# A change to a kernel

A Trainium2 kernel in raw Bass. Each change is traced through the code before it is run; then its result is given, and at the end why.

## The inputs

From the reference program:

~~~python
D_MODEL = 1024
BATCH = 1
SEQ = 256
DEPTH = 1
HG_HEADS = 4
HG_KDIM = 128
HG_VDIM = 128
HG_F = HG_HEADS * HG_KDIM
HG_V = HG_HEADS * HG_VDIM
HG_CHUNK = 64
MLA_HEADS = 8
MLA_NOPE = 64
MLA_ROPE = 32
MLA_VDIM = 64
MLA_QK = MLA_NOPE + MLA_ROPE
MLA_Q_RANK = 256
MLA_KV_RANK = 128
ATTN_BLOCK = 128
ROPE_THETA = 10000.0
N_GROUPS = 8
EXPERTS_PER_GROUP = 8
N_EXPERTS = N_GROUPS * EXPERTS_PER_GROUP
TOP_K = 2
D_EXPERT = 256
MOE_BLOCK = 128
PLE_DIM = 256
EPS = 1e-6
IN_WIDTHS = (HG_F, HG_F, HG_F, HG_V, HG_V, MLA_Q_RANK, MLA_KV_RANK, MLA_ROPE, D_MODEL, D_MODEL)
D_IN = HG_F * 3 + HG_V * 2 + MLA_Q_RANK + MLA_KV_RANK + MLA_ROPE + 2 * D_MODEL
GRID_W = 64
CTX_LEN = 256
CONV_W = 1024
CONV_K = 3
N_HEADS = 16
HEAD_DIM = 64
ATTN_W = N_HEADS * HEAD_DIM
WIN_ROWS_MAX = 8
WIN_COLS = 16
ROPE_BASE = 10000.0
N_BRANCH = 2
IN_SIZES = [CONV_W] * 4 + [ATTN_W] * 4 + [D_MODEL] * N_BRANCH
IN_COLS = sum(IN_SIZES)
K_OFF = 4 * CONV_W + ATTN_W
V_END = 4 * CONV_W + 3 * ATTN_W
def setup_inputs(seed=0):
    out = dict(first_inputs(seed))
    for name, value in second_inputs(seed + 1).items():
        if name != "x":
            out[name + "_2"] = value
    return out
def setup_inputs(seed=0):
    import zlib
    import numpy as np
    out = dict(_drawn_inputs(seed))
    spreads = {}
    factors = {'mla_qa_norm': 3.095,
     'mla_kva_norm': 3.132,
     'q_norm': 4.651,
     'k_norm': 4.314,
     'b_rg': 13.382,
     'b_re': 24.449,
     'conv_b_2': 8.0,
     'rpb_2': 31.596,
     'hg_lb': 3.985,
     'ln_ple': 4.85,
     'b_mod_2': 3.412,
     'post_g_2': 3.894}
    for name, (base, spread) in spreads.items():
        noise = np.random.default_rng([zlib.crc32(name.encode()), seed]).standard_normal(out[name].shape)
        drawn = base * np.exp(spread * noise) if base else spread * noise
        out[name] = __import__('jax').numpy.asarray(drawn.astype(out[name].dtype))
    for name, factor in factors.items():
        out[name] = (out[name] * factor).astype(out[name].dtype)
    return out
~~~

## The kernel

This version passes the check below. Parts that the changes do not touch are left out, as marked.

~~~python
from contextlib import ExitStack
import numpy as np
import concourse.bass as bass
from concourse import mybir
F32 = mybir.dt.float32
I32 = mybir.dt.int32
U8 = mybir.dt.uint8
ALU = mybir.AluOpType
ACT = mybir.ActivationFunctionType
AX_X = mybir.AxisListType.X
P = 128
T = 256
TT = T // P
D = 1024
DK = D // P
EPS = 1e-6
GH, GK = 4, 128
F_FLOOR = float(np.exp(-20.0))
MH, NOPE, ROPE, VD = 8, 64, 32, 64
QK = NOPE + ROPE
QR, KVR = 256, 128
NG, EPG = 8, 8
FE = 256
SLOT = 64
ROUNDS = (T - NG) // SLOT + NG
COL_Q, COL_FF, COL_FB, COL_V, COL_OG = 0, 512, 1024, 1536, 2048
COL_CQ, COL_CKV, COL_GA, COL_GB = 2560, 2816, 2976, 4000
H2, HD = 16, 64
# ... lines 29 to 31 left out
LEVELS = [128, 64, 32, 16, 8, "base_fwd", "base_bwd", "diag"]
# ... lines 33 to 35 left out
for _name, _n in (("pre_g_2", 8), ("b_mod_2", 16), ("conv_w_2", 24), ("conv_b_2", 8), ("c_2", 8), ("c_ctx_2", 8),
                  ("ln_mix", 8), ("ln_ple", 8), ("mla_qa_norm", 2), ("mla_kva_norm", 1), ("hg_lb", 16)):
    VEC_ROWS[_name] = (_at, _n)
# ... lines 39 to 45 stand in the diff
NCONST = _at
def constants():
    c = np.zeros((P, NCONST), np.float32)
    def put(name, value):
        a, n = CONST_COLS[name]
        c[:, a:a + n] = value
    i = np.arange(P)
# ... lines 53 to 65 stand in the diff
    d = np.arange(P) % HD
# ... lines 67 to 73 stand in the diff
    inside = (kc[None, :] >= start[:, None]) & (kc[None, :] < start[:, None] + WIN)
    put("winmask", np.where(inside, 0.0, -1e30))
    put("invfreq", 10000.0 ** (-np.arange(16, dtype=np.float32) / np.float32(16)))
    put("iota_slot", np.arange(P) % SLOT)
# ... lines 78 to 90 left out
def build(nc, a, out):
    with ExitStack() as ctx:
        sems = {}
        def S(name):
            if name not in sems:
                sems[name] = ctx.enter_context(nc.semaphore(name))
            return sems[name]
        def sb(name, shape, dt=F32):
            return ctx.enter_context(nc.sbuf_tensor(name, shape, dt))
        ring = sb("ring", [P, RING, 2048])
        X = sb("X", [P, TT, D])
        HN = sb("HN", [P, TT, D])
        HT = sb("HT", [P, DK, T])
# ... lines 104 to 112 left out
        PG = sb("PG", [P, D])
        POSI = sb("POSI", [P, TT], I32)
        SM = sb("SM", [P, 1200])
        RT = sb("RT", [P, 16], I32)
# ... lines 117 to 138 left out
        def const(name):
            at, n = CONST_COLS[name]
            return CST[:, at:at + n]
        def vec(name, k=0, n=1):
            at = VEC_ROWS[name][0] + k
            return VEC[:, at:at + n]
        def over(ap, *shape):
            return ap.to_broadcast([P] + list(shape))
        ident = const("ident")
# ... lines 148 to 152 left out
        GATE = area(7168, 16, T)
# ... lines 154 to 161 left out
        QKM = area(M0 + 3648, 2, TT, MH * QK)
# ... lines 163 to 173 left out
        OTG = area(M0 + 2048, GH, T)
        OTM = area(M0 + 3072, GH, T)
# ... lines 176 to 179 left out
        PTR = area(5632, 2, T)
# ... lines 181 to 195 left out
        PLT = area(10240, DK, T)
        E0 = 3072
        GA = area(E0 + 12304, DK, T)
# ... lines 199 to 207 left out
        RAW = area(E0 + 16400, 2, 512)
# ... lines 209 to 215 left out
        YF = area(E0 + 10256, TT, D)
        MODT = small(16, 2)
        CC = small(DK, 32)
        CSG = small(DK, 2)
        ACOL = small(2, DK)
# ... lines 221 to 231 left out
        MX, NMX, SUM, RSM = small(2, 2), small(2, 2), small(2, 2), small(2, 2)
        NMX2, SUM2, RSM2 = small(4), small(4), small(4)
        GMX, GEXP, GSM, PGR = small(2), small(TT, 8), small(2), small(2)
        VAL, VMX, GOH = small(TT, 8), small(2), small(TT, 8)
        EL, EL2, M1, M2, O1, O2 = small(TT, 8), small(TT, 8), small(2), small(2), small(TT, 8), small(TT, 8)
        DLT, E2W, DEN, W1, W2 = small(2), small(2), small(2), small(2), small(2)
        WT = small(TT, 8)
# ... lines 239 to 243 left out
        B = [ctx.enter_context(nc.psum_tensor(f"bank{i}", [P, 512], F32)) for i in range(8)]
        def wcols(w, c0, n, k=DK):
# ... lines 246 to 249 left out
        def fill(src, name, feature=True, ncols=256):
# ... lines 251 to 279 left out
        NRA = len(results)
# ... lines 281 to 299 left out
        of = {}
# ... lines 301 to 307 left out
        emptied, _n = {}, {"dve": 0, "act": 0}
        for i, r in enumerate(results):
            e = EMPTIER[r[0]]
            _n[e] += 1
            emptied[i] = (e, _n[e])
        def ready_sem(i):
            return ("res_a", i + 1) if i < NRA else ("res_c", i - NRA + 1)
        def wait_result(eng, i):
# ... lines 316 to 321 stand in the diff
            return max((j for j in range(i) if bank_no[j] == bank_no[i]), default=None)
        PAIRS = EPG // 2
# ... lines 324 to 360 left out
        def slot_view(f):
            _, k, n = fills[f]
            return ring[:, slot_of(f), 0:k * n].rearrange("p (k n) -> p k n", k=k)
        EARLY, SMALL = 16 * 12, 16 * 11
        NORMS = ["x", "lat", "ctx", "qk", "o", "hm", "ple", "two", "y"]
        NORMED = [n for n in NORMS if n not in ("ple", "y")]
        TURNS = ["x", "ctx", "hm", "ple", "two"]
        def nth(tag, seq=NORMS):
            return seq.index(tag) + 1
        block = ctx.enter_context(nc.Block())
        @block.sync
        def _(sp):
# ... lines 373 to 381 left out
            def expert_dma(j, g, extra=False):
                kind, e, half = moe_order[j]
                dst = expert_slot(j, extra)
                arrived = S("arr_extra") if extra else S(f"arr_m{moe_slot(j)}")
                if kind == "down":
                    src = a["w2"][0, bass.ds(g * EPG + e, 1), :, :].rearrange("o (c p) n -> p (o c) n", p=P)
                    sp.dma_start(dst.rearrange("p (c n) -> p c n", c=2), src).then_inc(arrived, 16)
                else:
                    name = ("w1", "w3")[half]
                    src = a[name][0, bass.ds(g * EPG + e, 1), :, :].rearrange("o (p k) n -> p (o k) n", p=P)
# ... lines 392 to 416 left out
            rounds = sp.value_load(RT[0:1, 0:1], min_val=4, max_val=ROUNDS)
# ... lines 418 to 423 left out
            for f in range(NA, NA + NC_):
# ... lines 425 to 428 left out
                sp.dma_start(slot_view(f), fills[f][0]).then_inc(S(f"arr_a{slot_of(f)}"), 16)
            for t in range(TT):
                for half in range(2):
                    sp.wait_ge(S("final"), 2 * t + half + 1)
                    c = slice(512 * half, 512 * half + 512)
                    sp.dma_start(out[0, t * P:t * P + P, c], HN[:, t, c]).then_inc(S("stored"), 16)
# ... lines 435 to 438 left out
        def _(pe):
            def wait_bank(i):
# ... lines 441 to 469 stand in the diff
                        mm.then_inc(S("turned"), 1)
            def cols(tile):
                return lambda k, t: tile[:, t, k * P:k * P + P]
            pe.wait_ge(S("early_in"), EARLY)
            pe.wait_ge(S("early_in"), EARLY)
            pe.transpose(B[0][:, 0:NVEC], VROW[0:NVEC, :], ident[0:NVEC, 0:NVEC]).then_inc(S("vec_ps"), 1)
            pe.wait_ge(S("normed"), nth("x", NORMED))
# ... lines 477 to 524 left out
            def gate_product(n=1):
                for _ in range(n):
                    i, part = gate_halves.pop(0)
# ... lines 528 to 580 left out
            for n, lv in enumerate(LEVELS):
# ... lines 582 to 586 left out
                if n >= 3:
                    pe.wait_ge(S("gla_a"), n - 2)
                for st in range(TT):
                    bank = B[GLA_BANKS[n % 3] + st]
                    for h in range(GH):
                        tt = 1 - st if lv == 128 else st
                        q = QT if lv == "diag" else DEC[n % 2][0].rearrange("p (h t) -> p h t", h=GH)
# ... lines 594 to 600 stand in the diff
                if j >= 2:
                    pe.wait_ge(S("cT"), 2 * j - 2)
                for k in (2 * j, 2 * j + 1):
# ... lines 604 to 611 stand in the diff
                        mm = pe.matmul(B[tt][:, h * P:h * P + P], sc, V[:, st, h * P:h * P + P],
                                       start=(st == 0), stop=(st == TT - 1))
            mm.then_inc(S("gla_o_ps"), 1)
            for c in range(GH):
                for t in range(TT):
                    mm = pe.transpose(B[4 + c // 2][:, (c % 2) * T + t * P:(c % 2) * T + t * P + P],
                                      OM[:, t, c * P:c * P + P], ident)
# ... lines 619 to 627 stand in the diff
                    mm = pe.transpose(B[4 + c // 2][:, (c % 2) * T + t * P:(c % 2) * T + t * P + P],
# ... lines 629 to 643 stand in the diff
            for t in range(TT):
# ... lines 645 to 655 left out
            U, ONE = const("ustrict"), const("ones")[:, 0:P]
            pe.matmul(B[5][:, 0:8], U, GOH[:, 0, :], start=True, stop=True)
            pe.matmul(B[5][:, 8:16], ONE, GOH[:, 0, :], start=True, stop=False)
            pe.matmul(B[5][:, 8:16], U, GOH[:, 1, :], start=False, stop=True)
# ... lines 660 to 666 stand in the diff
                if r is FIRST:
# ... lines 668 to 671 left out
                else:
# ... lines 673 to 679 stand in the diff
                        mm = pe.matmul(B[0][:, k * SLOT:k * SLOT + SLOT], HN[:, t, k * P:k * P + P], SEL[:, t, 0:SLOT],
                                       start=(t == 0), stop=(t == TT - 1))
                mm.then_inc(S("gath_ps"), 1)
            def moe_round(r, first=False):
                def at(n, k):
                    return r * n + k
                def up(p):
                    bank = B[3 + p % 2]
                    if p >= 2:
                        pe.wait_ge(S("hid"), at(PAIRS, p - 1))
# ... lines 690 to 723 left out
                def down(p):
                    pe.wait_ge(S("hht"), at(PAIRS, p + 1))
                    for e in range(2):
# ... lines 727 to 729 left out
                        for c in range(2):
                            for half in range(2):
                                mm = pe.matmul(B[5][half * SLOT:half * SLOT + SLOT, :],
                                               HHT[:, p % 2, c, e * SLOT:e * SLOT + SLOT], w[:, c, half * 512:half * 512 + 512],
                                               start=(p == 0 and e == 0 and c == 0),
                                               stop=(p == PAIRS - 1 and e == 1 and c == 1))
                        mm.then_inc(S("moe_used"), 1)
# ... lines 737 to 746 stand in the diff
                for p in range(PAIRS):
                    if p + 2 == PAIRS:
                        pe.wait_ge(S("sel"), at(1, 2))
# ... lines 750 to 756 left out
                pe.wait_ge(S("yy"), at(1, 1))
                pe.wait_ge(S("gath"), at(1, 2))
                for t in range(TT):
                    for half in range(2):
                        rows = slice(half * SLOT, half * SLOT + SLOT)
# ... lines 762 to 772 stand in the diff
            pe.wait_ge(S("ctx_done"), len(CTX))
            pe.wait_ge(S("table"), 1)
# ... lines 775 to 807 stand in the diff
            def scores2(u):
# ... lines 809 to 829 left out
            for u in range(H2):
                if u + 1 < H2:
                    scores2(u + 1)
                if u % 2 == 0:
                    i, part = conv_out[u // 2]
# ... lines 835 to 837 left out
                for n in (2 * u, 2 * u + 1):
# ... lines 839 to 841 left out
                    for kt in range(4):
# ... lines 843 to 858 stand in the diff
        def _(act):
            def sumsq(src, tag):
# ... lines 861 to 863 left out
            def turned(tag, done, gain, dst=HT):
                for k in range(4, 8):
                    if k % 2 == 0:
                        act.wait_ge(S("turned"), 4 * nth(tag, TURNS) - 3 + k // 2)
                    nc.scalar.activation(dst[:, k, :], B[4 + k // 2][:, (k % 2) * T:(k % 2) * T + T], ACT.Copy,
                                         scale=gain(k)).then_inc(S(done), 1)
            for name, (row, n) in VEC_ROWS.items():
                v = a[name]
                if name == "b_mod_2":
                    src = v[0, 0:2048].rearrange("(r p) -> r p", p=P)
                elif name == "conv_w_2":
                    src = v[0].rearrange("k (r p) -> (k r) p", p=P)
                elif name == "hg_lb":
                    src = v.rearrange("d j (r p) -> (d j r) p", p=P)
                elif name == "c_ctx_2":
                    src = v.rearrange("(r p) -> r p", p=P)
                else:
                    src = v[0].rearrange("(r p) -> r p", p=P)
# ... lines 882 to 958 left out
            scale = QK ** -0.5
            def context_turned(j):
                act.wait_ge(S("turned"), 4 * nth("ctx", TURNS) - 3 + j)
                for k in (2 * j, 2 * j + 1):
                    nc.scalar.activation(HT[:, k, :], B[6 + j % 2][:, (k % 2) * T:(k % 2) * T + T], ACT.Identity,
                                         scale=ACOL[:, 1, k:k + 1], bias=MODT[:, k, 1:2]).then_inc(S("cT"), 1)
# ... lines 965 to 969 left out
            def mla_exp(h):
# ... lines 971 to 973 left out
                for t in range(TT):
                    nc.scalar.activation(PR[:, h % 2, t, :], B[4 + h % 2][:, t * T:t * T + T], ACT.Exp, scale=scale,
                                         bias=NMX[:, h % 2, t:t + 1], accum_out=SUM[:, h % 2, t:t + 1])\
# ... lines 977 to 1002 left out
            for n in range(2, len(LEVELS) - 1):
                gla_exp(n)
                if n in (3, 4, 6):
                    gate_copy({3: 5, 4: 6, 6: 7}[n], ACT.Copy)
            act.wait_ge(S("emptied_act"), emptied[of["gate"][-1]][1])
# ... lines 1008 to 1015 stand in the diff
            act.wait_ge(S("acol"), 1)
            context_turned(0)
# ... lines 1018 to 1025 stand in the diff
            act.dma_start(PRAW[:], a["p"][0, 0].rearrange("(t p) d -> p t d", p=P)).then_inc(S("p_in"), 16)
            act.wait_ge(S("emptied_dve"), emptied[of["out"][-1]][1])
            sumsq(X, "hm")
# ... lines 1029 to 1031 left out
            nc.scalar.activation(PTR.rearrange("p a t -> p (a t)"), B[6][:, :], ACT.Copy).then_inc(S("pT"), 1)
            def embedding(n):
                i = of["pp"][n]
                wait_result(act, i)
                nc.scalar.activation(PP[:, :, 256 * n:256 * n + 256], bank_of(i)[:, :].rearrange("p (t c) -> p t c", t=TT),
                                     ACT.Copy).then_inc(S("emptied_act"), 1)
# ... lines 1038 to 1046 left out
            def moe_round(r):
                def at(n, k):
                    return r * n + k
# ... lines 1050 to 1063 left out
                act.wait_ge(S("moe_used"), at(NM, NM))
                nc.scalar.activation(YY, B[5][:, :], ACT.Copy).then_inc(S("yy"), 1)
                if isinstance(r, int) and (r, 3) in CTX_AT:
                    context(CTX_AT[(r, 3)], B[6])
            def context(n, bank):
                act.wait_ge(S("ctx_ps"), n + 1)
                _, kind, c = CTX[n]
                (context_keys if kind == "kc" else context_values)(c, bank).then_inc(S("ctx_done"), 1)
            for r in range(3):
                moe_round(r)
            act.wait_ge(S("table"), 1)
# ... lines 1075 to 1081 stand in the diff
                act.wait_ge(S("ple_x"), n + 1)
                for t in range(TT):
                    ins = nc.scalar.activation(HN[:, t, 256 * n:256 * n + 256], X[:, t, 256 * n:256 * n + 256], ACT.Square,
                                               accum_out=SS2[:, t, n:n + 1])
                return ins
            act.wait_ge(S("sumsq"), nth("ple"))
            for n, i in enumerate(of["ple"]):
# ... lines 1089 to 1091 left out
                if n == 0:
                    act.wait_ge(S("rms"), nth("ple"))
                for t in range(TT):
                    ins = nc.scalar.activation(SG[:, n % 2, t, :], bank_of(i)[:, t * 256:t * 256 + 256], ACT.Sigmoid,
                                               scale=rs["ple"][:, t:t + 1])
                ins.then_inc(S("emptied_act"), 1)
                if n >= 1:
                    square_two(n - 1)
            square_two(3).then_inc(S("sumsq"), 1)
# ... lines 1101 to 1106 stand in the diff
                                     ACT.Sigmoid).then_inc(S("sig2"), 1)
            for name, dst in (("ga", GA), ("gb", GB)):
                for n, i in enumerate(of[name]):
                    wait_result(act, i)
                    nc.scalar.activation(dst[:, 2 * n:2 * n + 2, :].rearrange("p a t -> p (a t)"), bank_of(i)[:, :],
                                         ACT.Sigmoid).then_inc(S("emptied_act"), 1)
# ... lines 1113 to 1135 left out
            def turned_weights(n):
# ... lines 1137 to 1141 left out
                nc.scalar.activation(turned2(c, e)[:, :, t * P:t * P + P],
                                     B[6 + n % 2][:, :].rearrange("p (k q) -> p k q", k=4), ACT.Copy).then_inc(S("na_pt"), 1)
            exp2(0)
            exp2(1)
            for n in range(H2 * TT):
                if n + 2 < H2 * TT:
                    exp2(n + 2)
# ... lines 1149 to 1156 stand in the diff
        def norm_rope(ve, link, s, tmp):
            x = QKM[:, s].rearrange("p t (h d) -> p (t h) d", h=MH)
            link(ve.tensor_tensor(x, x, over(RSH[:, 16 * s:16 * s + 16].unsqueeze(2), 16, QK), ALU.mult))
# ... lines 1160 to 1172 left out
        def _(pool):
# ... lines 1174 to 1181 left out
            for t in range(TT):
                dst = QKM[:, 1, t].rearrange("p (h d) -> p h d", h=MH)
# ... lines 1184 to 1202 left out
            for n, lv in enumerate(LEVELS[:-1]):
# ... lines 1204 to 1208 left out
                if isinstance(lv, int):
# ... lines 1210 to 1217 left out
                    ks = halves(dk)
# ... lines 1219 to 1263 left out
        def _(dve):
            V_ = nc.vector
            links = [0]
            def link(ins):
                links[0] += 1
                ins.then_inc(S("dve_chain"), 1)
                dve.wait_ge(S("dve_chain"), links[0])
# ... lines 1271 to 1282 left out
            def turned(tag, done, gain, ks=range(4), bias=None, first_bank=4, dst=HT):
                for k in ks:
                    if k % 2 == 0:
                        dve.wait_ge(S("turned"), 4 * nth(tag, TURNS) - 3 + k // 2)
                    src = B[first_bank + k // 2][:, (k % 2) * T:(k % 2) * T + T]
                    if bias is None:
                        V_.tensor_scalar(dst[:, k, :], src, gain(k), None, ALU.mult).then_inc(S(done), 1)
                    else:
                        V_.tensor_scalar(HT[:, k, :], src, gain(k), bias(k), ALU.mult, ALU.add).then_inc(S(done), 1)
# ... lines 1292 to 1308 left out
            V_.tensor_copy(CQ[:, :, :], tiles(i)).then_inc(S("emptied_dve"), 1)
            i = of["ckv"][0]
            wait_result(dve, i)
            V_.tensor_copy(CK[:, :, :], tiles(i)[:, :, 0:160]).then_inc(S("emptied_dve"), 1)
# ... lines 1313 to 1334 left out
                V_.tensor_copy(QKM[:, 0, :, 256 * n:256 * n + 256], tiles(i)).then_inc(S("emptied_dve"), 1)
# ... lines 1336 to 1354 left out
            V_.tensor_scalar(KQ, KQ, -1.0, float(np.pi / 2), ALU.mult, ALU.add).then_inc(S("ang"), 1)
# ... lines 1356 to 1398 left out
            scale = QK ** -0.5
# ... lines 1400 to 1409 left out
                V_.tensor_tensor_scan(FC[:, h, :], const("ones"), SF[:, h, :], 0.0, ALU.mult, ALU.add).then_inc(S("fsum"), 1)
                dve.wait_ge(S("fsum"), h + 1)
                V_.memset(BX[:, h, 0:1], 0.0)
                return V_.tensor_tensor_scan(BX[:, h, 1:T], const("ones")[:, 0:T - 1], SF[:, GH + h, 0:T - 1], 0.0,
                                             ALU.mult, ALU.add)
            def gla_operands(n):
                lv = LEVELS[n]
# ... lines 1417 to 1434 left out
            def gla_scores(n):
                lv = LEVELS[n]
                dve.wait_ge(S("gla_s"), n + 1)
# ... lines 1438 to 1443 stand in the diff
                    elif lv == 64:
# ... lines 1445 to 1451 stand in the diff
            for h in range(MH):
                if h + 1 < MH:
# ... lines 1454 to 1461 left out
                V_.tensor_tensor(OM[:, :, h * VD:h * VD + VD], B[h % 2][:, 0:TT * VD].rearrange("p (t v) -> p t v", t=TT),
                                 over(RSM[:, h % 2, :].unsqueeze(2), TT, VD), ALU.mult).then_inc(S("mla_o"), 1)
# ... lines 1464 to 1489 left out
                V_.tensor_tensor(pair(8, n), pair(8, n), bank_of(i)[:, :], ALU.mult).then_inc(S("emptied_dve"), 1)
# ... lines 1491 to 1493 left out
                V_.tensor_tensor(pair(0, n), pair(0, n), bank_of(i)[:, :], ALU.mult).then_inc(S("emptied_dve"), 1)
                dve.wait_ge(S("emptied_dve"), emptied[i][1])
                V_.tensor_tensor(pair(0, n), pair(0, n), pair(8, n), ALU.add).then_inc(S("merged"), 1)
            for n, i in enumerate(of["out"]):
                wait_result(dve, i)
                xs = X[:, :, 256 * n:256 * n + 256]
                V_.tensor_tensor(xs, xs, tiles(i), ALU.add).then_inc(S("emptied_dve"), 1)
# ... lines 1501 to 1519 left out
            V_.tensor_tensor(GEXP, g, over(GMX.unsqueeze(2), TT, 8), ALU.subtract).then_inc(S("gdiff"), 1)
            dve.wait_ge(S("group"), 1)
            for t in range(TT):
                link(V_.tensor_tensor(GEX, LGT[:, t, 8:72].rearrange("p (g e) -> p g e", g=NG),
                                      over(GOH[:, t, :].unsqueeze(2), NG, EPG), ALU.mult))
                link(V_.tensor_reduce(EL[:, t, :], GEX.rearrange("p g e -> p e g"), AX_X, ALU.add))
            link(first_max(EL, M1, O1))
# ... lines 1527 to 1543 stand in the diff
            link(V_.tensor_scalar(NR, CNT, 0.5, None, ALU.is_gt))
            for lot in range(1, T // SLOT):
                link(V_.scalar_tensor_tensor(out=NR, in0=CNT, scalar=SLOT * lot + 0.5, in1=NR, op0=ALU.is_gt, op1=ALU.add))
            link(V_.tensor_scalar(NR[:, 0:1], NR[:, 0:1], 1.0, None, ALU.max))
            link(V_.tensor_tensor_scan(ENDS, const("ones")[:, 0:8], NR, 0.0, ALU.mult, ALU.add))
# ... lines 1549 to 1568 left out
            def moe_round(r):
                def at(n, k):
                    return r * n + k
# ... lines 1572 to 1579 left out
                for p in range(PAIRS):
                    bank = B[3 + p % 2]
                    dve.wait_ge(S("moe_sig"), at(PAIRS, p + 1))
                    V_.tensor_tensor(SGM[:, p % 2], SGM[:, p % 2], bank[:, 0:FE], ALU.mult).then_inc(S("moe_silu"), 1)
                    if p == PAIRS - 1:
                        dve.wait_ge(S("gath_ps"), at(1, 2))
                        gathered()
                    dve.wait_ge(S("moe_silu"), at(PAIRS, p + 1))
                    V_.scalar_tensor_tensor(out=HHR[:, p % 2], in0=bank[:, FE:2 * FE], scalar=WPR[:, p:p + 1],
                                            in1=SGM[:, p % 2], op0=ALU.mult, op1=ALU.mult).then_inc(S("hid"), 1)
                    if p == 0:
                        dve.wait_ge(S("str"), at(1, 1))
# ... lines 1592 to 1604 stand in the diff
                moe_round(r)
            rounds = dve.value_load(RT[0:1, 0:1], min_val=4, max_val=ROUNDS)
            with dve.Fori(3, rounds) as r:
# ... lines 1608 to 1610 left out
            for n, i in enumerate(of["ple"]):
                dve.wait_ge(S("emptied_act"), emptied[i][1])
                link(V_.tensor_tensor(SG[:, n % 2], SG[:, n % 2], PP[:, :, 256 * n:256 * n + 256], ALU.mult))
                xs = X[:, :, 256 * n:256 * n + 256]
                V_.tensor_tensor(xs, xs, SG[:, n % 2], ALU.add).then_inc(S("ple_x"), 1)
# ... lines 1616 to 1622 stand in the diff
            V_.memset(UC[:, :, T + 1:T + 2], 0.0)
            def two(tile, n):
# ... lines 1625 to 1627 left out
            for n, i in enumerate(of["b"]):
                wait_result(dve, i)
                dve.wait_ge(S("emptied_dve"), emptied[of["za"][n]][1])
                V_.tensor_tensor(two(YA, n), two(YA, n), bank_of(i)[:, :], ALU.mult).then_inc(S("emptied_dve"), 1)
            for n, i in enumerate(of["xin"]):
                wait_result(dve, i)
                dve.wait_ge(S("emptied_act"), emptied[of["c"][n]][1])
# ... lines 1635 to 1637 left out
            dve.wait_ge(S("emptied_dve"), emptied[of["xin"][-1]][1])
# ... lines 1639 to 1646 left out
            for m in range(8):
                conv_chunk(m).then_inc(S("conv"), 1)
# ... lines 1649 to 1658 stand in the diff
                if m >= 4:
                    V_.tensor_tensor(dst, dst, RTM[:, m % 2, :], ALU.add).then_inc(S("roped"), 1)
                else:
                    link(V_.tensor_tensor(dst, dst, RTM[:, m % 2, :], ALU.add))
                    V_.tensor_scalar(dst, dst, s, None, ALU.mult).then_inc(S("roped"), 1)
            def conv_gate(n):
                i = of["yconv"][n]
                wait_result(dve, i)
                V_.tensor_tensor(two(GA, n), two(GA, n), bank_of(i)[:, :], ALU.mult).then_inc(S("emptied_dve"), 1)
# ... lines 1668 to 1681 left out
                V_.tensor_tensor(HT[:, c, :], B[0][:, 0:T], ZB[:, c, :], ALU.mult).then_inc(S("na_o"), 1)
# ... lines 1683 to 1698 left out
            for n, i in enumerate(of["yattn"]):
                wait_result(dve, i)
                V_.tensor_tensor(two(GB, n), two(GB, n), bank_of(i)[:, :], ALU.mult).then_inc(S("emptied_dve"), 1)
# ... lines 1702 to 1709 stand in the diff
                link(V_.tensor_reduce(ss["y"][:, t:t + 1], SSY[:, t, :], AX_X, ALU.add))
                V_.tensor_scalar(ss["y"][:, t:t + 1], ss["y"][:, t:t + 1], 1.0 / D, EPS, ALU.mult, ALU.add)\
                  .then_inc(S("y_ms"), 1)
            def out_final(t, half):
                dve.wait_ge(S("y_gain"), 4 * t + 2 * half + 2)
                dve.wait_ge(S("y_rms"), t + 1)
# ... lines 1716 to 1732 stand in the diff
          "w_in_2", "conv_w_2", "conv_b_2", "w_out_conv_2", "w_out_attn_2", "w_o_2"]
# ... lines 1734 to 1754 left out
~~~

## The check

Each version is built for the chip and then run in the instruction-level simulator with its race detector on. The run must end, and the outputs must be finite and agree with the reference within bounds. A version can fail by a data race, a semaphore race, a deadlock, NaN or inf, wrong values, a read of memory that it has not written, or a refusal by the build. The simulator fills memory that was never written with NaN and refuses most reads of bytes that still belong to an earlier tile.

## Change 1, to the kernel above

~~~diff
--- before.py
+++ after.py
@@ -39,7 +39,7 @@
     _at += _n
 NVEC = _at
 CONST_COLS, _at = {}, 0
-for _name, _n in (("ident", 128), ("ustrict", 128), ("ones", 256), ("rot", 128), ("cosT", 256), ("sinT", 256),
+for _name, _n in (("ident", 128), ("ustrict", 128), ("ones", 256), ("cosT", 256), ("sinT", 256),
                   ("winmask", 256), ("invfreq", 16), ("iota_slot", 128), ("rev8", 8), ("pick2", 2), ("row0", 128), ("round_id", ROUNDS)):
     CONST_COLS[_name] = (_at, _n)
     _at += _n
@@ -53,13 +53,6 @@
     put("ident", np.eye(P))
     put("ustrict", i[:, None] < i[None, :])
     put("ones", 1.0)
-    rot = np.zeros((P, P))
-    for r in range(P):
-        if (r % 32) < 16:
-            rot[r + 16, r] = -1.0
-        else:
-            rot[r - 16, r] = 1.0
-    put("rot", rot)
     half = HD // 2
     inv = 10000.0 ** (-np.arange(0, half, 2, dtype=np.float32) / np.float32(half))
     t = np.arange(T)
@@ -67,7 +60,7 @@
     where = np.where(d[:, None] < 32, (t // GW)[None, :], (t % GW)[None, :]).astype(np.float32)
     ang = where * inv.astype(np.float32)[d % 16][:, None]
     put("cosT", np.cos(ang.astype(np.float64)))
-    put("sinT", np.sin(ang.astype(np.float64)))
+    put("sinT", np.sin(ang.astype(np.float64)) * np.where(i % 32 < 16, -1.0, 1.0)[:, None])
     qc = i % GW
     start = np.clip(qc - WIN // 2, 0, GW - WIN)
     kc = np.arange(T) % GW
@@ -316,6 +309,10 @@
             n, v = ready_sem(i)
             eng.wait_ge(S(n), v)
         bank_no = [2 + n % 2 if r[0] == "gate" else 1 if r[0] == "yconv" else n % 4 for n, r in enumerate(results)]
+        for i, n in zip(of["pp"], (0, 1, 3, 2)):
+            bank_no[i] = n
+        for i, n in zip(of["yattn"], (2, 3, 1, 0)):
+            bank_no[i] = n
         def bank_of(i):
             return B[bank_no[i]]
         def bank_before(i):
@@ -441,29 +438,40 @@
                 if bank_before(i) is not None:
                     e, n = emptied[bank_before(i)]
                     pe.wait_ge(S("emptied_" + e), n)
-            def product(i, act, first=None, parts=(0, 1)):
+            def wait_emptied(i):
+                pe.wait_ge(S("emptied_" + emptied[i][0]), emptied[i][1])
+            def product(i, act, first=None, parts=(0, 1), ks=None, ahead=None):
                 name, f, c0, feature, n = results[i]
-                if first is None and 0 in parts:
+                begins = 0 in parts and (ks is None or 0 in ks)
+                if first is None and begins:
                     wait_bank(i)
-                if c0 == 0 and 0 in parts:
+                if c0 == 0 and begins:
                     wait_slot(pe, f)
                 w, bank = slot_view(f), bank_of(i)
                 k_n = fills[f][1]
                 for part in parts:
-                    for k in range(k_n):
+                    for k in ks or range(k_n):
+                        if ahead is not None and part == parts[0]:
+                            ahead(k)
                         if feature:
                             mm = pe.matmul(bank[:, part * T:part * T + T], w[:, k, c0 + part * P:c0 + part * P + P],
                                            act[:, k, :], start=(k == 0), stop=(k == k_n - 1))
                         else:
                             mm = pe.matmul(bank[:, part * 256:part * 256 + n], act[:, k, part * P:part * P + P],
                                            w[:, k, c0:c0 + n], start=(k == 0), stop=(k == k_n - 1))
-                if 1 in parts:
+                if 1 in parts and (ks is None or k_n - 1 in ks):
                     mm.then_inc(S(ready_sem(i)[0]), 1)
-            def products(name, act):
+            def products(name, act, ahead=None):
                 for i in of[name]:
-                    product(i, act)
-            def turn_rows(src, first_bank=4):
+                    product(i, act, ahead=ahead if i == of[name][0] else None)
+            def pairs_of(sem, base=0):
+                return lambda k: pe.wait_ge(S(sem), base + k // 2 + 1) if k % 2 == 0 else None
+            def two_engines(first, second):
+                return lambda k: pe.wait_ge(S(first if k < 4 else second), k % 4 + 1)
+            def turn_rows(src, first_bank=4, halfway=None):
                 for k in range(DK):
+                    if halfway is not None and k == DK // 2:
+                        halfway()
                     for t in range(TT):
                         mm = pe.transpose(B[first_bank + k // 2][:, (k % 2) * T + t * P:(k % 2) * T + t * P + P], src(k, t), ident)
                     if k % 2 == 1:
@@ -594,7 +602,8 @@
                         k = DEC[n % 2][1].rearrange("p (h t) -> p h t", h=GH)
                         mm = pe.matmul(bank[:, h * P:h * P + P], k[:, h, st * P:st * P + P],
                                        q[:, h, tt * P:tt * P + P], start=True, stop=True)
-                mm.then_inc(S("gla_s"), 1)
+                    if st == TT - 1 or lv == "diag":
+                        mm.then_inc(S("gla_s"), 1)
             def turn_context(j, bank):
                 if j == 0:
                     pe.wait_ge(S("normed"), nth("ctx", NORMED))
@@ -604,8 +613,8 @@
                     for t in range(TT):
                         mm = pe.transpose(bank[:, (k % 2) * T + t * P:(k % 2) * T + t * P + P], HN[:, t, k * P:k * P + P], ident)
                 mm.then_inc(S("turned"), 1)
-            pe.wait_ge(S("gla_a"), len(LEVELS))
             for tt in range(TT):
+                pe.wait_ge(S("gla_a"), len(LEVELS) + tt)
                 for h in range(GH):
                     for st in range(TT):
                         sc = AD[:, st, h, :] if st == tt else AXX[:, st, h, :]
@@ -619,9 +628,8 @@
             mm.then_inc(S("omT_ps"), 1)
             turn_context(0, B[6])
             turn_context(1, B[7])
-            pe.wait_ge(S("omT"), 1)
             pe.wait_ge(S("gla_o"), 1)
-            products("yb", OTM)
+            products("yb", OTM, ahead=pairs_of("omT"))
             pe.wait_ge(S("normed"), nth("o", NORMED))
             for c in range(GH):
                 for t in range(TT):
@@ -629,15 +637,14 @@
                                       OO[:, t, c, :], ident)
             mm.then_inc(S("ogT_ps"), 1)
             turn_context(2, B[6])
-            pe.wait_ge(S("ogT"), 1)
-            products("ya", OTG)
+            products("ya", OTG, ahead=pairs_of("ogT"))
             turn_context(3, B[7])
-            pe.wait_ge(S("merged"), 4)
-            products("out", GATE[:, 0:8, :])
+            products("out", GATE[:, 0:8, :], ahead=pairs_of("merged"))
+            pe.wait_ge(S("cT"), 8)
+            product(of["kc"][0], HT, parts=(0,), ks=range(2))
             pe.wait_ge(S("emptied_dve"), emptied[of["out"][-1]][1])
-            pe.wait_ge(S("cT"), 8)
             turn_rows(lambda k, t: X[:, t, :].rearrange("p (q k) -> p k q", k=DK)[:, k, :])
-            product(of["kc"][0], HT, parts=(0,))
+            product(of["kc"][0], HT, parts=(0,), ks=range(2, DK))
             pe.wait_ge(S("rT_dve"), 4)
             pe.wait_ge(S("rT_act"), 4)
             pe.wait_ge(S("small_in"), SMALL)
@@ -660,7 +667,8 @@
             pe.matmul(B[5][:, 16:24], ONE, GOH[:, 0, :], start=True, stop=False)
             pe.matmul(B[5][:, 16:24], ONE, GOH[:, 1, :], start=False, stop=True).then_inc(S("rank_ps"), 1)
             pe.wait_ge(S("pT"), 1)
-            products("pp", PTR)
+            for i in of["pp"][:-1]:
+                product(i, PTR)
             FIRST = 0
             def slot_in(j, r):
                 n = moe_slot(j)
@@ -673,7 +681,7 @@
                     pe.wait_ge(S(f"arr_m{n}"), r * slot_sum[n] + (slot_after[j] - missing.get(n, 0)))
             def expert_weights(j, r, k):
                 return expert_slot(j, r is FIRST and j in EXTRA).rearrange("p (k n) -> p k n", k=k)
-            SCATTER = (0, 1, 2, 5)
+            SCATTER = (0, 1, 5, 2)
             def gather():
                 for k in range(DK):
                     for t in range(TT):
@@ -737,10 +745,14 @@
                 pe.wait_ge(S("gath"), at(1, 1))
                 up(0)
                 if not first:
-                    pe.wait_ge(S("moe_x"), r)
+                    pe.wait_ge(S("moe_x"), 2 * r + 1)
+                if first:
+                    wait_emptied(of["pp"][3])
                 for t in range(TT):
                     mm = pe.transpose(B[2][:, t * P:t * P + P], SEL[:, t, :], ident)
                 mm.then_inc(S("str_ps"), 1)
+                if first:
+                    pe.wait_ge(S("moe_x"), 1)
                 for t in range(TT):
                     mm = pe.matmul(B[1][:, 0:EPG], SEL[:, t, :], WT[:, t, :], start=(t == 0), stop=(t == TT - 1))
                 mm.then_inc(S("sel_ps"), 1)
@@ -762,11 +774,12 @@
                         mm = pe.matmul(B[SCATTER[2 * t + half]][:, :], STR[rows, t * P:t * P + P], YY[rows, :],
                                        start=True, stop=True)
                 mm.then_inc(S("scat_ps"), 1)
-            for i in range(NRA - 4, NRA):
-                pe.wait_ge(S("emptied_" + emptied[i][0]), emptied[i][1])
             pe.wait_ge(S("normed"), nth("hm", NORMED))
             pe.wait_ge(S("sel"), 1)
+            wait_emptied(of["pp"][0])
             gather()
+            product(of["pp"][-1], PTR)
+            wait_emptied(of["pp"][2])
             moe_round(FIRST, first=True)
             for r in (1, 2):
                 moe_round(r)
@@ -775,33 +788,19 @@
             rounds = pe.value_load(RT[0:1, 0:1], min_val=4, max_val=ROUNDS)
             with pe.Fori(3, rounds) as r:
                 moe_round(r)
-            pe.wait_ge(S("moe_x"), rounds + 0)
-            turn_rows(cols(X))
-            pe.wait_ge(S("pleT_dve"), 4)
-            pe.wait_ge(S("pleT_act"), 4)
+            pe.wait_ge(S("moe_x"), rounds * 2)
+            turn_rows(cols(X), halfway=lambda: pe.wait_ge(S("moe_x"), rounds * 2 + 1))
             for i in of["ple"]:
-                product(i, PLT, first=True)
+                product(i, PLT, first=True, ahead=two_engines("pleT_dve", "pleT_act") if i == of["ple"][0] else None)
             products("vc", HT)
             pe.wait_ge(S("normed"), nth("two", NORMED))
             turn_rows(cols(HN))
-            pe.wait_ge(S("twoT"), 8)
-            for name in ("zb", "ga", "gb", "za", "b", "c", "xin"):
+            products("zb", HT, ahead=two_engines("twoT", "twoT_act"))
+            for name in ("ga", "gb", "za", "b", "c", "xin"):
                 products(name, HT)
-            def rotate(m):
-                i = (of["q2"] + of["k2"])[m]
-                pe.wait_ge(S("emptied_act"), emptied[i][1])
-                if m >= 2:
-                    pe.wait_ge(S("roped"), m - 1)
-                pe.matmul(B[4 + m % 2][:, :], const("rot"), RAW[:, m % 2, :], start=True, stop=True)\
-                  .then_inc(S("rot_ps"), 1)
-            for m, i in enumerate(of["q2"] + of["k2"]):
-                product(i, HT)
-                if m:
-                    rotate(m - 1)
-            product(of["v2"][0], HT)
-            rotate(7)
-            for i in of["v2"][1:]:
-                product(i, HT)
+            products("q2", HT)
+            products("k2", HT)
+            products("v2", HT)
             pe.wait_ge(S("roped"), 8)
             for i in of["v2"]:
                 pe.wait_ge(S("emptied_" + emptied[i][0]), emptied[i][1])
@@ -843,16 +842,16 @@
                         mm = pe.transpose(B[6 + n % 2][:, kt * P:kt * P + P], PR2[:, n % 4, kt * P:kt * P + P], ident)
                     mm.then_inc(S("na_pT"), 1)
             values2(H2 // 2 - 1)
-            pe.wait_ge(S("na_o"), H2 // 2)
-            products("yattn", HT)
-            pe.wait_ge(S("merged2"), 4)
+            products("yattn", HT, ahead=lambda k: pe.wait_ge(S("na_o"), k + 1))
             for t in range(TT):
                 for n, i in enumerate(of["wo"]):
                     _, f, _, _, _ = results[i]
                     if t == 0:
                         wait_slot(pe, f)
                     for k in range(DK):
-                        mm = pe.matmul(B[4 * t + n][:, 0:256], GA[:, k, t * P:t * P + P], slot_view(f)[:, k, :],
+                        if t == n == 0:
+                            pairs_of("merged2")(k)
+                        mm = pe.matmul(B[4 - 4 * t + n][:, 0:256], GA[:, k, t * P:t * P + P], slot_view(f)[:, k, :],
                                        start=(k == 0), stop=(k == DK - 1))
                     mm.then_inc(S("wo_ps"), 1)
         @block.scalar
@@ -1008,8 +1007,8 @@
             nc.scalar.activation(GATE[:, 2:8, :], GATE[:, 2:8, :], ACT.Sigmoid).then_inc(S("gate_sig"), 1)
             act.wait_ge(S("omT_ps"), 1)
             for c in range(2):
-                ins = nc.scalar.activation(OTM[:, 2 * c:2 * c + 2, :].rearrange("p a t -> p (a t)"), B[4 + c][:, :], ACT.Copy)
-            ins.then_inc(S("omT"), 1)
+                nc.scalar.activation(OTM[:, 2 * c:2 * c + 2, :].rearrange("p a t -> p (a t)"), B[4 + c][:, :], ACT.Copy)\
+                  .then_inc(S("omT"), 1)
             act.wait_ge(S("gla_o"), 1)
             nc.scalar.activation(OSQ, OO.rearrange("p t h v -> p (t h) v"), ACT.Square).then_inc(S("sumsq"), 1)
             act.wait_ge(S("mod_in"), 1)
@@ -1018,8 +1017,8 @@
             context_turned(1)
             act.wait_ge(S("ogT_ps"), 1)
             for c in range(2):
-                ins = nc.scalar.activation(OTG[:, 2 * c:2 * c + 2, :].rearrange("p a t -> p (a t)"), B[4 + c][:, :], ACT.Copy)
-            ins.then_inc(S("ogT"), 1)
+                nc.scalar.activation(OTG[:, 2 * c:2 * c + 2, :].rearrange("p a t -> p (a t)"), B[4 + c][:, :], ACT.Copy)\
+                  .then_inc(S("ogT"), 1)
             context_turned(2)
             context_turned(3)
             act.wait_ge(S("normed"), nth("o", NORMED))
@@ -1075,7 +1074,7 @@
             rounds = act.value_load(RT[0:1, 0:1], min_val=4, max_val=ROUNDS)
             with act.Fori(3, rounds) as r:
                 moe_round(r)
-            act.wait_ge(S("moe_x"), rounds + 0)
+            act.wait_ge(S("moe_x"), rounds * 2 + 1)
             sumsq(X, "ple")
             turned("ple", "pleT_act", lambda k: vec("ln_ple", k), PLT)
             def square_two(n):
@@ -1101,6 +1100,11 @@
             for n, i in enumerate(of["vc"]):
                 wait_result(act, i)
                 context_values(2 + n, bank_of(i)).then_inc(S("emptied_act"), 1)
+            for k in range(4, 8):
+                if k % 2 == 0:
+                    act.wait_ge(S("turned"), 4 * nth("two", TURNS) - 3 + k // 2)
+                nc.scalar.activation(HT[:, k, :], B[4 + k // 2][:, (k % 2) * T:(k % 2) * T + T], ACT.Identity,
+                                     scale=ACOL[:, 0, k:k + 1], bias=MODT[:, k, 0:1]).then_inc(S("twoT_act"), 1)
             for n, i in enumerate(of["zb"]):
                 wait_result(act, i)
                 nc.scalar.activation(ZB[:, 2 * n:2 * n + 2, :].rearrange("p a t -> p (a t)"), bank_of(i)[:, :],
@@ -1149,8 +1153,8 @@
                 turned_weights(n)
             for t in range(TT):
                 for n in range(4):
-                    act.wait_ge(S("y_gain"), 4 * t + n + 1)
-                    nc.scalar.activation(HN[:, t, 256 * n:256 * n + 256], B[4 * t + n][:, 0:256], ACT.Square,
+                    act.wait_ge(S("wo_ps"), 4 * t + n + 1)
+                    nc.scalar.activation(HN[:, t, 256 * n:256 * n + 256], B[4 - 4 * t + n][:, 0:256], ACT.Square,
                                          accum_out=SSY[:, t, n:n + 1]).then_inc(S("y_sq"), 1)
         M_TMP_K = area(M0, 4, TT, MH * 16)
         M_TMP_Q = area(M0 + 6720, 4, TT, MH * 16)
@@ -1438,6 +1442,8 @@
                 if n:
                     dve.wait_ge(S("gla_a"), n)
                 for st in range(TT):
+                    if lv == "diag" and st:
+                        dve.wait_ge(S("gla_s"), n + 2)
                     bank = B[GLA_BANKS[n % 3] + st][:, :].rearrange("p (h t) -> p h t", h=GH)
                     if lv == 128:
                         ins = V_.tensor_copy(AXX[:, st], bank)
@@ -1445,7 +1451,8 @@
                         ins = V_.tensor_copy(AD[:, st], bank)
                     else:
                         ins = V_.copy_predicated(AD[:, st], over(MSK[:, MASK_OF[lv]:MASK_OF[lv] + 1, :], GH, P), bank)
-                ins.then_inc(S("gla_a"), 1)
+                    if st == TT - 1 or lv == "diag":
+                        ins.then_inc(S("gla_a"), 1)
             dve.wait_ge(S("logf"), 1)
             dve.wait_ge(S("qk_pool"), 1)
             mla_max(0)
@@ -1527,17 +1534,6 @@
             link(V_.scalar_tensor_tensor(out=EL2, in0=O1, scalar=-1e30, in1=EL, op0=ALU.mult, op1=ALU.add))
             link(first_max(EL2, M2, O2))
             V_.tensor_tensor(DLT, M2, M1, ALU.subtract).then_inc(S("ediff"), 1)
-            dve.wait_ge(S("gexp"), 1)
-            link(V_.tensor_reduce(GSM, GEXP, AX_X, ALU.add))
-            link(V_.reciprocal(PGR, GSM))
-            dve.wait_ge(S("eexp"), 1)
-            link(V_.tensor_scalar(DEN, E2W, 1.0, None, ALU.add))
-            link(V_.reciprocal(W1, DEN))
-            link(V_.tensor_tensor(W1, W1, PGR, ALU.mult))
-            link(V_.tensor_tensor(W2, W1, E2W, ALU.mult))
-            link(V_.tensor_tensor(O1, O1, over(W1.unsqueeze(2), TT, 8), ALU.mult))
-            link(V_.tensor_tensor(O2, O2, over(W2.unsqueeze(2), TT, 8), ALU.mult))
-            V_.tensor_tensor(WT, O1, O2, ALU.add)
             dve.wait_ge(S("rank_ps"), 1)
             V_.tensor_copy(RK, B[5][:, 0:16].rearrange("p (t g) -> p t g", t=TT))
             link(V_.tensor_copy(CNT, B[5][:, 16:24]))
@@ -1592,13 +1588,24 @@
                         dve.wait_ge(S("pos_next"), at(1, 1))
                         select()
                 dve.wait_ge(S("scat_ps"), at(1, 1))
-                for t in range(TT):
-                    for half in range(2):
+                for half in range(2):
+                    for t in range(TT):
                         xs = X[:, t, half * 512:half * 512 + 512]
-                        ins = V_.tensor_tensor(xs, xs, B[(0, 1, 2, 5)[2 * t + half]][:, :], ALU.add)
-                ins.then_inc(S("moe_x"), 1)
-                dve.wait_ge(S("moe_x"), at(1, 1))
+                        ins = V_.tensor_tensor(xs, xs, B[(0, 1, 5, 2)[2 * t + half]][:, :], ALU.add)
+                    ins.then_inc(S("moe_x"), 1)
+                dve.wait_ge(S("moe_x"), at(2, 3))
             select()
+            dve.wait_ge(S("gexp"), 1)
+            link(V_.tensor_reduce(GSM, GEXP, AX_X, ALU.add))
+            link(V_.reciprocal(PGR, GSM))
+            dve.wait_ge(S("eexp"), 1)
+            link(V_.tensor_scalar(DEN, E2W, 1.0, None, ALU.add))
+            link(V_.reciprocal(W1, DEN))
+            link(V_.tensor_tensor(W1, W1, PGR, ALU.mult))
+            link(V_.tensor_tensor(W2, W1, E2W, ALU.mult))
+            link(V_.tensor_tensor(O1, O1, over(W1.unsqueeze(2), TT, 8), ALU.mult))
+            link(V_.tensor_tensor(O2, O2, over(W2.unsqueeze(2), TT, 8), ALU.mult))
+            V_.tensor_tensor(WT, O1, O2, ALU.add).then_inc(S("moe_x"), 1)
             dve.wait_ge(S("gath_ps"), 1)
             gathered()
             for r in range(3):
@@ -1616,7 +1623,7 @@
             dve.wait_ge(S("sumsq"), nth("two"))
             link(V_.tensor_reduce(ss["two"], SS2, AX_X, ALU.add))
             normalize(X, "two")
-            turned("two", "twoT", lambda k: ACOL[:, 0, k:k + 1], range(DK), lambda k: MODT[:, k, 0:1])
+            turned("two", "twoT", lambda k: ACOL[:, 0, k:k + 1], bias=lambda k: MODT[:, k, 0:1])
             for n, i in enumerate(of["zb"]):
                 silu_result(ZB[:, 2 * n:2 * n + 2, :].rearrange("p a t -> p (a t)"), i, "sig2", n + 1)
             V_.memset(UC[:, :, 0:1], 0.0)
@@ -1649,10 +1656,10 @@
                 s = 1.0 if m >= 4 else HD ** -0.5
                 dst = two(QT2 if m < 4 else KT2, m % 4)
                 i = (of["q2"] + of["k2"])[m]
-                dve.wait_ge(S("rot_ps"), m + 1)
+                dve.wait_ge(S("emptied_act"), emptied[i][1])
                 d3 = dst.rearrange("p (a t) -> p a t", a=2)
-                V_.tensor_tensor(d3, B[4 + m % 2][:, :].rearrange("p (a t) -> p a t", a=2),
-                                 over(const("sinT").unsqueeze(1), 2, T), ALU.mult)
+                link(V_.stream_shuffle(dst, RAW[:, m % 2, :], [(lane + 16) % 32 for lane in range(32)]))
+                V_.tensor_tensor(d3, d3, over(const("sinT").unsqueeze(1), 2, T), ALU.mult)
                 raw = RAW[:, m % 2, :].rearrange("p (a t) -> p a t", a=2)
                 link(V_.tensor_tensor(RTM[:, m % 2, :].rearrange("p (a t) -> p a t", a=2), raw,
                                       over(const("cosT").unsqueeze(1), 2, T), ALU.mult))
@@ -1702,8 +1709,8 @@
                 dve.wait_ge(S("emptied_dve"), emptied[i][1])
                 V_.tensor_tensor(two(GA, n), two(GA, n), two(GB, n), ALU.add).then_inc(S("merged2"), 1)
             def out_gain(t, n):
-                dve.wait_ge(S("wo_ps"), 4 * t + n + 1)
-                V_.tensor_tensor(YF[:, t, 256 * n:256 * n + 256], B[4 * t + n][:, 0:256], PG[:, 256 * n:256 * n + 256],
+                dve.wait_ge(S("y_sq"), 4 * t + n + 1)
+                V_.tensor_tensor(YF[:, t, 256 * n:256 * n + 256], B[4 - 4 * t + n][:, 0:256], PG[:, 256 * n:256 * n + 256],
                                  ALU.mult).then_inc(S("y_gain"), 1)
             def out_norm(t):
                 dve.wait_ge(S("y_sq"), 4 * t + 4)
@@ -1716,17 +1723,13 @@
                 c = slice(512 * half, 512 * half + 512)
                 V_.scalar_tensor_tensor(out=HN[:, t, c], in0=YF[:, t, c], scalar=rs["y"][:, t:t + 1], in1=X[:, t, c],
                                         op0=ALU.mult, op1=ALU.add).then_inc(S("final"), 1)
-            for n in range(4):
-                out_gain(0, n)
-            out_norm(0)
-            out_gain(1, 0)
-            for half in range(2):
-                out_final(0, half)
-            for n in range(1, 4):
-                out_gain(1, n)
-            out_norm(1)
-            for half in range(2):
-                out_final(1, half)
+            for t in range(TT):
+                for n in range(3):
+                    out_gain(t, n)
+                out_norm(t)
+                out_gain(t, 3)
+                for half in range(2):
+                    out_final(t, half)
 _NAMES = ["x", "p", "positions", "ln_mix", "w_in", "hg_lb", "hg_onorm", "w_oA", "mla_qa_norm", "mla_kva_norm", "w_uq",
           "w_ukv", "q_norm", "k_norm", "w_oB", "w_out", "ln_moe", "w_rg", "b_rg", "w_re", "b_re", "w1", "w3", "w2",
           "ln_ple", "w_ple_gate", "w_ple_proj", "c_2", "ctx_2", "c_ctx_2", "w_mod_2", "b_mod_2", "pre_g_2", "post_g_2",
~~~

### Trace

1. The hunks in order.
- Constants: `rot` goes, `sinT` gains a sign.
- `bank_no`: `pp` on banks 0,1,3,2; `yattn` on 2,3,1,0.
- PE helpers: `product` gets `ks` and `ahead`; `turn_rows` gets `halfway`.
- GLA: the `diag` level increments `gla_s` and `gla_a` twice.
- `yb`, `ya`, `out`: whole waits become waits per pair (`omT`, `ogT`, `merged`). `kc[0]` is split at k=2.
- MoE: `pp[3]` moves behind the gather, `SCATTER` becomes (0,1,5,2), `moe_x` counts 2 per round plus 1 for `WT`.
- After MoE: `ple`, `zb` and `yattn` wait per k; ACT turns half of "two"; rotation becomes `stream_shuffle`.
- Tail: `wo` banks become `4 - 4*t + n`; ACT squares before DVE's gain.

2. Does the new rotation give the same values? Old: column r with r%32<16 gives -raw[r+16], the others raw[r-16]. The mask `(lane + 16) % 32` swaps the same halves, and it is its own inverse, so the direction of the mask does not matter. `np.where(i % 32 < 16, -1.0, 1.0)` supplies the sign. Operands are fp32 in SBUF, 512 elements each. `link` orders the shuffle before the in-place multiply; the linked RTM multiply stands behind that before `dst` is read. The added read of RAW follows `emptied_act` for the same m and precedes `roped`. ACT's reuse wait is left out, but DVE's cosine read of the same bytes already needed protection.

3. `diag` counts: n=0..6 gives `gla_s`=1..7, then st=0 gives 8 and st=1 gives 9. DVE waits 8, then `n + 2`=9. `gla_a` likewise ends at 8, 9. PE at tt=0 waits 8, reads AD[:,0] and AXX[:,1]; at tt=1 it waits 9 and reads AD[:,1]. Can PE's write of B[0] meet DVE's read of the second diag bank? That bank is `GLA_BANKS[1]+1`, which cannot be 0 for a nonnegative base; B[1] is written only after 9. Clean.

4. `omT` and `ogT`: each copy of c fills k=2c,2c+1. The k=0 trip waits 1, k=2 waits 2. Both copies are therefore done within the first product, before PE rewrites banks 4 and 5. `merged` n covers GATE 2n,2n+1: k=0,2,4,6 wait 1,2,3,4. This matches.

5. `kc[0]` split: ks 0,1 starts the group with `start=(k == 0)`; ks 2..7 adds. Between them `turn_rows` writes banks 4 to 7 only, while the group lies in a bank `n % 4`. The start flag clears bits only in its own bank, as the Trainium skill's PSUM page states, so the partial sum survives. `begins` is false the second time, so no second bank wait occurs. `cT` 8 now precedes the first piece, and it also covers HT and ACT's reads of banks 6 and 7.

6. MoE banks at the start. Gather writes B[0] after `wait_emptied(pp[0])`. `pp[3]` goes to bank 2 through `wait_bank`. B[3] waits for `pp[2]`; ACT empties in order, so this also covers `pp[1]` on B[1]. The transposes to B[2] wait for `pp[3]`. Could ACT's embedding 3 block DVE's selection? `pp[3]` needs `sel`, and `select()` now stands before DVE's waits on `gexp` and `eexp`, so those ACT results are not needed first. The unseen part is ACT's lines 1038 to 1046, along with aliases of PTR, which is now read while `gathered()` may write. No printed line shows an overlap.

7. `WT` moved behind `select()`. Its writer increments `moe_x` to 1, and PE waits 1 before the matmul reading `WT`. Its inputs O1, O2, E2W and GEXP have their own small tiles; the printed lines show nothing overwriting them.

8. `moe_x`: round 0 gives 2, 3; round r ends at 2r+3. DVE waits `at(2, 3)`, PE enters r with 2r+1. For rounds=4 the final values are 8 after half 0 and 9 after half 1. PE waits 8, then 9 in `halfway`; ACT waits 9.

9. Does `turn_rows(cols(X))` at 8 hit a bank DVE still reads? Half 0 used B[0] (t=0) and B[5] (t=1, index 2). Half 1 reads B[1] and B[2]. PE writes B[4], B[5] before `halfway`, then B[6], B[7]. It reads X columns below 512 while DVE writes from 512. PE and DVE use the same tuple, so values match.

10. `pleT` and `twoT`: k<4 waits DVE 1..4, k>=4 waits ACT 1..4. For "two", ACT waits `turned` 19 and 20, with banks 6 and 7 and HT k 4..7; DVE has banks 4 and 5 and k 0..3. `products("vc", HT)` stands before `turn_rows`, and MATMULs complete in program order per the Trainium skill's TensorE page, so HT is free. MODT and ACOL were ready well before.

11. `yattn`: the first product waits `na_o` k+1 up to 8, so B[0] is free when the fourth reaches it. Bank 1 waits for the last `yconv`. The score banks were consumed before `values2` could finish, through `na_pT` and `na_pt`.

12. `wo`: t=0 uses B[4..7], free after the attention; t=1 uses B[0..3], emptied since `merged2` reached 4 in the first product. ACT squares after `wo_ps`, DVE reads the same bank after `y_sq`: never together. `out_norm` waits `y_sq` 4t+4, which ACT reaches without DVE. `out_final` at half 1 needs `y_gain` 4t+4, issued just before. HN is overwritten only after all four squares.

13. Weighing: every printed count and bank closes. The riskiest new access is PE's write of B[5] while DVE still adds half 1; `SCATTER = (0, 1, 5, 2)` with the wait at `rounds * 2` closes it. What remains is possible trouble in hidden lines: waiters on changed semaphores, ACT order around the embeddings, and PTR aliases. The forecast is a pass.

Verdict before the run: it passes the check (chance of passing: 77 in 100).

### Result

The version passed the check. It also gave the right result on a Trainium2 chip.

## Why change 1 passed

A near version failed with a data race:

~~~text
PsumBankConflict: PSUM bank conflict (core 0): DVE READ(bank0) and the earlier PE WRITE(bank0) both use PSUM bank 0, partitions 0-31, and nothing orders them: the earlier instruction is PE instruction #3145 and engine DVE is only synchronized with PE instructions through #3144.
Prior Instruction I-4012 :  PE Matmult wait:S[merged2]>=1 out=[dt.float32@bank0_set:[[512, 128], [1, 256]]] in=[dt.float32@ring_set+4096:[[16384, 128], [1, 256]], dt.float32@AR_set+15376:[[25152, 128], [1, 128]]] start_tensor_calc=True stop_tensor_calc=False tile_size=(128, 128) tile_position=(0, 0) 
[cut]
~~~

From that version to this one:

~~~diff
--- before.py
+++ after.py
@@ -852,5 +852,5 @@
                         if t == n == 0:
                             pairs_of("merged2")(k)
-                        mm = pe.matmul(B[4 * t + n][:, 0:256], GA[:, k, t * P:t * P + P], slot_view(f)[:, k, :],
+                        mm = pe.matmul(B[4 - 4 * t + n][:, 0:256], GA[:, k, t * P:t * P + P], slot_view(f)[:, k, :],
                                        start=(k == 0), stop=(k == DK - 1))
                     mm.then_inc(S("wo_ps"), 1)
@@ -1155,5 +1155,5 @@
                 for n in range(4):
                     act.wait_ge(S("wo_ps"), 4 * t + n + 1)
-                    nc.scalar.activation(HN[:, t, 256 * n:256 * n + 256], B[4 * t + n][:, 0:256], ACT.Square,
+                    nc.scalar.activation(HN[:, t, 256 * n:256 * n + 256], B[4 - 4 * t + n][:, 0:256], ACT.Square,
                                          accum_out=SSY[:, t, n:n + 1]).then_inc(S("y_sq"), 1)
         M_TMP_K = area(M0, 4, TT, MH * 16)
@@ -1711,5 +1711,5 @@
             def out_gain(t, n):
                 dve.wait_ge(S("y_sq"), 4 * t + n + 1)
-                V_.tensor_tensor(YF[:, t, 256 * n:256 * n + 256], B[4 * t + n][:, 0:256], PG[:, 256 * n:256 * n + 256],
+                V_.tensor_tensor(YF[:, t, 256 * n:256 * n + 256], B[4 - 4 * t + n][:, 0:256], PG[:, 256 * n:256 * n + 256],
                                  ALU.mult).then_inc(S("y_gain"), 1)
             def out_norm(t):
~~~

The most breakable place is the first `wo` product. `pairs_of("merged2")` makes its k=0 matmul wait for only `merged2` 1, so it may start while DVE still works on later `yattn` results. The four `yattn` results lie on banks 2, 3, 1, 0, so the fourth is on B[0].

In the near version `B[4 * t + n]` put t=0, n=0 on B[0]. The message names that matmul: `wait:S[merged2]>=1`, bank 0, `start_tensor_calc=True`. The DVE instruction is not printed; likely it is the fourth `yattn` multiply reading `bank_of(i)`. Nothing makes the matmul wait for it.

Here `B[4 - 4 * t + n]` gives t=0 banks 4 to 7. During t=0, n=0 the waits at k=0, 2, 4, 6 are for 1, 2, 3, 4. DVE adds the fourth pair only after `emptied_dve` for the fourth `yattn`, so `merged2` 4 means B[0..3] have been read before t=1 writes them. ACT and DVE use the same index, and DVE's `y_sq` wait keeps them apart in one bank. The deciding rule is the PSUM page's: two engines must be ordered per bank and quadrant. The message reports a breach of it.

The trace in hindsight. Step 12 decided it: t=0 on B[4..7], and t=1 on B[0..3] only after `merged2` reached 4 in the first product. The bank order 2, 3, 1, 0 of step 1 shows why B[0] is the late one. Step 13 names the B[5] write as riskiest; its order also holds, but the near run broke at the `wo` banks.

Steps 11 and 12 rest partly on left-out lines, for the score banks and for "free after the attention". Step 6 leaves the PTR alias open and step 13 the ACT order; the simulator pass settles these for the checker, and the chip gave the right result on the run made.

To carry over. When one whole wait is split into waits per k, check which PSUM bank the first matmul now writes, and whether the weaker first count covers the last reader of that bank.
